# A change to a kernel

A Trainium2 kernel in Tile for eight cores. Each change is traced through the code before it is run; then its result is given, and at the end why.

## The inputs

From the reference program:

~~~python
D_MODEL = 1024
BATCH = 1
SEQ = 512
DEPTH = 2
CHUNK = 64
N_A = DEPTH // 2
N_B = DEPTH - N_A
HGRN_EXPAND = 128
HGRN_HEADS = D_MODEL // 128
HGRN_FDIM = HGRN_HEADS * HGRN_EXPAND
HGRN_VDIM = D_MODEL // HGRN_HEADS
DIFF_HEADS = D_MODEL // 128
DIFF_HEAD_DIM = D_MODEL // DIFF_HEADS // 2
Q_BLOCK = 128
REL_BUCKETS = 32
REL_MAX_DIST = 128
D_FF = 4 * D_MODEL
EPS = 1e-6
NEG_INF = -1e30
kernel_name = "yoco_hgrn2_diffattn_trunk"
_drawn_inputs = setup_float32
def setup_float32(seed: int = 0) -> dict:
    key = jax.random.key(0)
    ks = jax.random.split(key, 24)
    D = D_MODEL
    def w(k, shape, fan_in):
        return jax.random.normal(k, shape, jnp.float32) * fan_in ** -0.5
    def gain(k, shape):
        return 1.0 + 0.05 * jax.random.normal(k, shape, jnp.float32)
    return {
        "x": jax.random.normal(ks[0], (BATCH, SEQ, D), jnp.float32),
        "a_norm_pre": gain(ks[1], (N_A, D)),
        "a_norm_post": gain(ks[2], (N_A, D)),
        "a_w_in": w(ks[3], (N_A, D, 2 * HGRN_FDIM + 2 * D), D),
        "a_lb": 0.1 * jax.random.normal(ks[4], (N_A, HGRN_FDIM), jnp.float32),
        "a_gate_norm": gain(ks[5], (N_A, HGRN_VDIM)),
        "a_w_out": w(ks[6], (N_A, D, D), D),
        "kv_norm": gain(ks[7], (D,)),
        "w_kv": w(ks[8], (D, 2 * D), D),
        "b_norm_pre": gain(ks[9], (N_B, D)),
        "b_norm_post": gain(ks[10], (N_B, D)),
        "b_w_q": w(ks[11], (N_B, D, D), D),
        "b_lambda": 0.1 * jax.random.normal(ks[12], (N_B, 4, DIFF_HEAD_DIM), jnp.float32),
        "b_subln": gain(ks[13], (N_B, 2 * DIFF_HEAD_DIM)),
        "b_w_out": w(ks[14], (N_B, D, D), D),
        "rel_bias": 0.2 * jax.random.normal(ks[15], (REL_BUCKETS, 2 * DIFF_HEADS), jnp.float32),
        "mlp_norm_pre": gain(ks[16], (DEPTH, D)),
        "mlp_norm_post": gain(ks[17], (DEPTH, D)),
        "mlp_w_up": w(ks[18], (DEPTH, D, D_FF), D),
        "mlp_w_down": w(ks[19], (DEPTH, D_FF, D), D_FF),
    }
def setup_float32(seed=0):
    import zlib
    import numpy as np
    out = dict(_drawn_inputs(seed))
    spreads = {}
    factors = {'b_norm_pre': 4.135}
    for name, (base, spread) in spreads.items():
        noise = np.random.default_rng([zlib.crc32(name.encode()), seed]).standard_normal(out[name].shape)
        drawn = base * np.exp(spread * noise) if base else spread * noise
        out[name] = __import__('jax').numpy.asarray(drawn.astype(out[name].dtype))
    for name, factor in factors.items():
        out[name] = (out[name] * factor).astype(out[name].dtype)
    return out
def setup_inputs():
    return {k: jnp.asarray(v).astype(jnp.bfloat16) for k, v in setup_float32(0).items()}
~~~

## The kernel

This version passes the check below.

~~~python
import math
from contextlib import ExitStack
import numpy as np
import ml_dtypes
import concourse.bass as bass
import concourse.tile as tile
from concourse import mybir
BF = mybir.dt.bfloat16
F32 = mybir.dt.float32
U8 = mybir.dt.uint8
ACT = mybir.ActivationFunctionType
ALU = mybir.AluOpType
AX = mybir.AxisListType
ALL8 = ("core_a", "core_b", "hbm")
GROUP = [list(range(8))]
EPS = 1e-6
LAM_INIT = 0.8 - 0.6 * math.exp(-0.3 * 1)
NEG = -1e30
CHUNKS = ((0, 1), (1, 2), (2, 4), (4, 6), (6, 8))
RCHUNKS = ((0, 2), (2, 4), (4, 6), (6, 7), (7, 8))
def input_shard_spec():
    return {
        "x": (None, ALL8, None),
        "b_w_q": (None, None, ALL8),
        "mlp_w_up": (None, None, ALL8),
        "mlp_w_down": (None, ALL8, None),
        "rel_bias": (None, ALL8),
    }
def _level_masks():
    m = np.zeros((128, 7, 64), np.uint8)
    for lv in range(7):
        h = 1 << lv
        for c in range(64):
            blk = c // h
            m[blk * 2 * h: blk * 2 * h + h, lv, c] = 1
    return m.reshape(128, 7 * 64)
def _bucket_onehot():
    r = np.arange(-511, 129)
    half, max_exact = 16, 8
    ret = np.where(r > 0, half, 0)
    n = np.abs(r)
    nf = np.maximum(n, 1).astype(np.float32)
    large = max_exact + (
        np.log(nf / np.float32(max_exact)) / np.float32(math.log(128 / max_exact)) * np.float32(half - max_exact)
    ).astype(np.int32)
    large = np.minimum(large, half - 1)
    b = ret + np.where(n < max_exact, n, large)
    oh = np.zeros((32, 640), np.float32)
    oh[b, np.arange(640)] = 1.0
    return oh.astype(ml_dtypes.bfloat16)
def kernel(tc: tile.TileContext, ins: dict, outs: list) -> None:
    nc = tc.nc
    with ExitStack() as ctx:
        W = ctx.enter_context(tc.sbuf_pool(name="w", bufs=1))
        S = ctx.enter_context(tc.sbuf_pool(name="s", bufs=1))
        R = ctx.enter_context(tc.sbuf_pool(name="r", bufs=2))
        PS = ctx.enter_context(tc.psum_pool(name="ps", bufs=7))
        PW = ctx.enter_context(tc.psum_pool(name="pw", bufs=1))
        DR = ctx.enter_context(tc.tile_pool(name="dr", bufs=1, space=bass.MemoryType.DRAM))
        cnt = [0]
        cnt_ag = [0]
        def nm(p):
            cnt[0] += 1
            return f"{p}{cnt[0]}"
        last_exp = [None]
        last_h2 = [None]
        def nosync(a, b):
            tc.add_manual_dep(a.ins, b.ins.name, mybir.DependencyInfo(mybir.DependencyClass.NoSync, mybir.DependencyReason.DATA), reason="order")
        def psum(shape, dt=F32):
            return PS.tile(shape, dt, name=nm("ps"), tag="mm")
        xr = S.tile([64, 1024], BF, name="xr", tag="xr")
        nc.sync.dma_start(out=xr[:], in_=ins["x"][0, :, :])
        ident = W.tile([128, 128], BF, name="ident")
        nc.scalar.preload_act_table_set("natural_log_exp_and_others")
        nc.scalar.dma_start(out=ident[:], in_=nc.inline_tensor(np.eye(128, dtype=np.float32).astype(ml_dtypes.bfloat16), name="c_ident")[:, :])
        pid = nc.sync.partition_id()
        vr0 = S.tile([8, 128], BF, name="vr0")
        nc.sync.dma_start(out=vr0[:], in_=ins["a_norm_pre"][0, :].rearrange("(b p) -> b p", p=128))
        win = {}
        wi_v = ins["a_w_in"][0, :, :].rearrange("(k p) (a c) -> p k a c", p=128, a=4)
        def load_win(a):
            t = W.tile([128, 8, 128], BF, name=f"win{a}")
            win[a] = t
            return lambda: nc.sync.dma_start(out=t[:], in_=wi_v[:, :, a, bass.ds(pid * 128, 128)])
        def after(t, evt):
            nc.vector.tensor_copy(t, evt)
        load_win(1)()
        load_win(0)()
        win_late = [load_win(3), load_win(2)]
        vr = S.tile([67, 128], BF, name="vr")
        vecs = [
            ("a_norm_post", 0, 1), ("mlp_norm_pre", None, 2), ("mlp_norm_post", None, 2),
            ("kv_norm", None, 1), ("b_norm_pre", 0, 1), ("b_norm_post", 0, 1),
        ]
        lmask = W.tile([128, 7, 64], U8, name="lmask")
        dmask = W.tile([128, 128], U8, name="dmask")
        def load_vecs():
            nc.sync.dma_start(out=lmask[:], in_=nc.inline_tensor(_level_masks(), name="c_lmask")[:, :].rearrange("p (l c) -> p l c", l=7))
            o = 0
            for n, r, m in vecs:
                src = ins[n][r, :] if r is not None else (ins[n][:] if m == 1 else ins[n][:, :].flatten())
                nc.sync.dma_start(out=vr[o:o + 8 * m, :], in_=src.rearrange("(b p) -> b p", p=128))
                o += 8 * m
            nc.sync.dma_start(out=vr[64:65, :], in_=ins["a_gate_norm"][0:1, :])
            nc.sync.dma_start(out=vr[65:66, :], in_=ins["b_subln"][0:1, :])
            nc.sync.dma_start(out=vr[66:67, :], in_=ins["b_subln"][0:1, :])
        def square(name, k, c):
            return W.tile([128, k, c], BF, name=name, tag=name)
        def load_sq(t, ap):
            nc.sync.dma_start(out=t[:], in_=ap.rearrange("(k p) c -> p k c", p=128))
        wout_a, wout_b = square("wout_a", 8, 1024), square("wout_b", 8, 1024)
        wup = [square(f"wup{l}", 8, 512) for l in range(2)]
        wdn = [square(f"wdn{l}", 4, 1024) for l in range(2)]
        wqkv = W.tile([128, 8, 3, 128], BF, name="wqkv")
        wkv_v = ins["w_kv"][:, :].rearrange("(k p) (a c) -> p k a c", p=128, a=2)
        onehot = W.tile([32, 640], BF, name="onehot")
        relb = W.tile([32, 2], BF, name="relb")
        lamr = W.tile([128, 4, 64], BF, name="lamr")
        flip = W.tile([128, 128], BF, name="flip")
        def load_attn():
            nc.sync.dma_start(out=onehot[:], in_=nc.inline_tensor(_bucket_onehot(), name="c_onehot")[:, :])
            nc.sync.dma_start(out=relb[:], in_=ins["rel_bias"][:, :])
            nc.sync.dma_start(out=lamr[:], in_=ins["b_lambda"][:, :, :].to_broadcast([128, 4, 64]))
            nc.sync.dma_start(out=flip[:], in_=nc.inline_tensor(np.eye(128, dtype=np.float32)[::-1].copy().astype(ml_dtypes.bfloat16), name="c_flip")[:, :])
            nc.sync.dma_start(out=wqkv[:, :, 0, :], in_=ins["b_w_q"][0, :, :].rearrange("(k p) c -> p k c", p=128))
            for a in range(2):
                nc.sync.dma_start(out=wqkv[:, :, 1 + a, :], in_=wkv_v[:, :, a, bass.ds(pid * 128, 128)])
        ones1k = W.tile([128, 128], BF, name="ones1k")
        nc.vector.memset(ones1k[:], 1.0 / 1024)
        ones128 = W.tile([128, 128], BF, name="ones128")
        nc.vector.memset(ones128[:], 1.0 / 128)
        nc.gpsimd.tensor_copy(dmask[:], ident[:])
        wz = W.tile([128, 512], BF, name="wz")
        nc.gpsimd.memset(wz[:], 0.5)
        def warm(n, rhs, after_=None, cols=512):
            pw = PW.tile([128, 512], F32, name=nm("pw"), tag="pw")
            for _ in range(n):
                mm = nc.tensor.matmul(pw[:, 0:cols], lhsT=ones1k[:], rhs=rhs[:, 0:cols], start=True, stop=True)
                if after_ is not None:
                    nosync(mm, after_)
            return mm
        warm(6, wz)
        pv0 = psum([128, 8], BF)
        nc.tensor.transpose(pv0[:], vr0[:], ident[0:8, 0:8])
        gain0 = W.tile([128, 8], F32, name="gain0")
        nc.vector.tensor_copy(gain0[:], pv0[:])
        gains = W.tile([128, 67], F32, name="gains")
        G_APOST, G_PRE, G_POST, G_KV, G_BPRE, G_BPOST, G_GATE, G_SUB = 0, (8, 16), (24, 32), 40, 48, 56, 64, 65
        def gain(i):
            return gains[:, i:i + 8].unsqueeze(2).to_broadcast([128, 8, 64])
        def over_blocks(r):
            return r[:].unsqueeze(1).to_broadcast([128, 8, 64])
        def mean_sq(src, nwarm=0, ea=None, pool=None, behind=None):
            sq = R.tile([128, 8, 64], BF, name=nm("sq"), tag="sq")
            ms = psum([128, 64]) if pool is None else pool.tile([128, 64], F32, name=nm("pw"), tag="pw")
            if ea is not None:
                mm = nc.tensor.matmul(ms[:], lhsT=ident[:], rhs=ea[:], start=True, stop=False)
                nosync(mm, behind)
            b = 0
            for part in src:
                e = b + part.shape[1]
                nc.scalar.activation(sq[:, b:e, :], part, ACT.Square)
                for k in range(b, e):
                    mm = nc.tensor.matmul(ms[:], lhsT=ones1k[:], rhs=sq[:, k, :], start=(k == 0 and ea is None), stop=(k == 7))
                b = e
            if nwarm:
                warm(nwarm, sq[:].rearrange("p b t -> p (b t)"), mm)
            return ms
        def rpow(ms, e, name, bias=EPS):
            r = R.tile([128, 64], F32, name=nm(name), tag=name)
            ln = R.tile([128, 64], F32, name=nm("ln"), tag="ln")
            nc.scalar.activation(ln[:], ms[:], ACT.Ln, bias=bias)
            last_exp[0] = nc.scalar.activation(r[:], ln[:], ACT.Exp, scale=e)
            return r
        def all_gather(src, name, ch=CHUNKS, extra=None):
            g = [S.tile([128, e - b, 8, 64], BF, name=f"{name}{c}", tag=f"ag{c}_{cnt_ag[0] % 2}") for c, (b, e) in enumerate(ch)]
            cnt_ag[0] += 1
            flat = {}
            for c, (b, e) in enumerate(ch):
                v = g[c][:].rearrange("p b r t -> p b (r t)")
                for k in range(b, e):
                    flat[k] = v[:, k - b, :]
            outs_ = [t[:] for t in g]
            if extra is not None:
                outs_.append(extra[0][:])
            with tc.collective(replica_groups=GROUP, shared_outs=outs_, sems=len(outs_)) as cc:
                incs = [
                    cc.remote_dma_broadcast_einops(g[c][:], src[:, b:e, :], remote_sem=cc.sems[c], repeat="R p b t -> S p b R t")
                    for c, (b, e) in enumerate(ch)
                ]
                for c in range(len(ch)):
                    cc.wait_inc(cc.sems[c], incs[c], acquire=[g[c][:]])
                if extra is not None:
                    more = extra[1](lambda k: flat[k])
                    inc = cc.remote_dma_broadcast_einops(extra[0][:], more[:], remote_sem=cc.sems[-1], repeat="R p t -> S p R t")
                    cc.wait_inc(cc.sems[-1], inc, acquire=[extra[0][:]])
            return lambda k: flat[k], lambda k, j: flat[k][:, j * 128:(j + 1) * 128]
        xsq = R.tile([64, 1024], BF, name="xsq", tag="hw")
        xss = W.tile([64, 2], F32, name="xss")
        xc = 608
        nc.scalar.activation(xsq[:, 0:xc], xr[:, 0:xc], ACT.Square, accum_out=xss[:, 0:1])
        nc.vector.tensor_tensor(xsq[:, xc:], xr[:, xc:], xr[:, xc:], ALU.mult)
        nc.vector.reduce_sum(xss[:, 1:2], xsq[:, xc:], AX.X)
        xs = W.tile([64, 1], F32, name="xs")
        nc.vector.tensor_tensor(xs[:], xss[:, 0:1], xss[:, 1:2], ALU.add)
        nc.scalar.activation(xs[:], xs[:], ACT.Ln, bias=EPS, scale=1.0 / 1024)
        xsr = W.tile([64, 1], F32, name="xsr")
        last_exp[0] = nc.scalar.activation(xsr[:], xs[:], ACT.Exp, scale=-0.5)
        sig_tab = nc.scalar.preload_act_table(ACT.Sigmoid)
        nosync(sig_tab, last_exp[0])
        xrn = S.tile([64, 1024], BF, name="xrn")
        xn = S.tile([128, 8, 64], BF, name="xn")
        px = [psum([128, 2, 64], BF) for _ in range(4)]
        for c in range(4):
            nc.vector.tensor_scalar(xrn[:, c * 256:(c + 1) * 256], xr[:, c * 256:(c + 1) * 256], xsr[:], None, ALU.mult)
        for c in range(4):
            for b in range(2):
                xt = nc.tensor.transpose(px[c][:, b, :], xrn[:, (2 * c + b) * 128:(2 * c + b + 1) * 128], ident[0:64, 0:64])
            nc.vector.tensor_tensor(xn[:, 2 * c:2 * c + 2, :], px[c][:], gain0[:, 2 * c:2 * c + 2].unsqueeze(2).to_broadcast([128, 2, 64]), ALU.mult)
        warm(6, wz, xt)
        G, Gt = all_gather(xn, "gx", ((0, 1), (1, 3), (3, 5), (5, 8)))
        for a, ld in zip((3, 2), win_late):
            after(win[a][0:1, 0, 0:1], xn[0:1, 7, 0:1])
            ld()
        load_vecs()
        for t in (wup[0], wout_a):
            after(t[0:1, 0, 0:1], xn[0:1, 7, 0:1])
        load_sq(wup[0], ins["mlp_w_up"][0, :, :])
        load_sq(wout_a, ins["a_w_out"][0, :, :])
        pxt = psum([128, 8, 64], BF)
        for b in range(8):
            nc.tensor.transpose(pxt[:, b, :], xr[:, b * 128:(b + 1) * 128], ident[0:64, 0:64])
        hT = S.tile([128, 8, 64], F32, name="hT0")
        nc.scalar.activation(hT[:], pxt[:], ACT.Copy)
        pf, pq, pg, pvv = psum([128, 512]), psum([128, 512]), psum([128, 512]), psum([128, 4, 128])
        for k in range(8):
            for a, p in ((1, pf), (0, pq)):
                mm = nc.tensor.matmul(p[:], lhsT=win[a][:, k, :], rhs=G(k), start=(k == 0), stop=(k == 7))
        with tc.issue_after(mm.ins):
            for k in range(8):
                mm = nc.tensor.matmul(pg[:], lhsT=win[3][:, k, :], rhs=G(k), start=(k == 0), stop=(k == 7))
        T0 = S.tile([128, 512], F32, name="T0")
        QK = [S.tile([128, 2, 512], BF, name=f"QK{i}") for i in range(2)]
        sgq = S.tile([128, 512], BF, name="sgq")
        sgg = S.tile([128, 512], BF, name="sgg")
        with tc.issue_after(sig_tab.ins):
            nc.scalar.activation(T0[:], pf[:], ACT.Sigmoid)
            nc.scalar.activation(sgq[:], pq[:], ACT.Sigmoid)
            nc.scalar.activation(QK[0][:, 1, :], pf[:], ACT.Sigmoid, scale=-1.0)
            odd = lambda t: t.rearrange("p (n two) -> p n two", two=2)[:, :, 1]
            nc.scalar.activation(odd(QK[1][:, 1, :]), odd(pf[:]), ACT.Sigmoid, scale=-1.0)
            s4 = nc.scalar.activation(sgg[:], pg[:], ACT.Sigmoid)
        ln_tab = nc.scalar.preload_act_table_set("natural_log_exp_and_others")
        nosync(ln_tab, s4)
        q0 = S.tile([128, 512], BF, name="q0")
        nc.vector.tensor_tensor(q0[:], pq[:], sgq[:], ALU.mult)
        nc.vector.tensor_tensor(QK[0][:, 0, :], q0[:], T0[:], ALU.mult)
        V = S.tile([128, 4, 128], BF, name="V")
        ST = S.tile([128, 512], BF, name="ST")
        nc.gpsimd.memset(ST[:], 0.0)
        pd = psum([128, 512])
        with tc.issue_after(mm.ins):
            for j in range(4):
                c = slice(j * 128, (j + 1) * 128)
                nc.tensor.matmul(pd[:, c], lhsT=QK[0][:, 1, c], rhs=q0[:, c], start=True, stop=True)
        prev = [None, None]
        T = T0
        for lv in range(7):
            h = 1 << lv
            n = 256 // h
            X, Y = QK[lv % 2], QK[(lv + 1) % 2]
            p = psum([128, 256])
            for j in range(4):
                rhs = X[:, 0, j * 128:(j + 1) * 128].rearrange("p (n two h) -> p n two h", two=2, h=h)[:, :, 1, :]
                mm = nc.tensor.matmul(p[:, j * 64:(j + 1) * 64], lhsT=X[:, 1, j * 128:(j + 1) * 128], rhs=rhs, start=True, stop=True)
            with tc.issue_after(mm.ins):
                if lv < 4:
                    for k in range(8):
                        mv = nc.tensor.matmul(pvv[:, lv, :], lhsT=Gt(k, lv), rhs=win[2][:, k, :], start=(k == 0), stop=(k == 7))
                if lv == 4:
                    pv = psum([128, 67], BF)
                    nc.tensor.transpose(pv[:], vr[:], ident[0:67, 0:67])
            Tv = T[:].rearrange("p (n two) -> p n two", two=2)
            half = lambda t, a, two: t[:, a, :].rearrange("p (n two h) -> p n two h", two=2, h=h)[:, :, two, :]
            qu = nc.vector.tensor_tensor(half(Y, 0, 1), half(X, 0, 1), Tv[:, :, 0].unsqueeze(2).to_broadcast([128, n, h]), ALU.mult)
            nc.gpsimd.tensor_tensor(half(Y, 1, 0), half(X, 1, 0), Tv[:, :, 1].unsqueeze(2).to_broadcast([128, n, h]), ALU.mult)
            if lv < 2:
                with tc.issue_after(qu.ins):
                    nc.vector.tensor_copy(half(Y, 0, 0), half(X, 0, 0))
                    if lv:
                        nc.vector.tensor_copy(half(Y, 1, 1), half(X, 1, 1))
                cpy = None
            else:
                nc.scalar.activation(half(Y, 1, 1), half(X, 1, 1), ACT.Copy)
                cpy = nc.scalar.activation(half(Y, 0, 0), half(X, 0, 0), ACT.Copy)
            for emit, ins_ in zip(prev, (qu, cpy)):
                if emit is not None:
                    with tc.issue_after(ins_.ins):
                        emit()
            prev = [None, None]
            Tn = S.tile([128, n], F32, name=f"T{lv + 1}")
            nc.vector.tensor_tensor(Tn[:], Tv[:, :, 0], Tv[:, :, 1], ALU.mult)
            T = Tn
            if lv < 4:
                def emit(lv=lv, h=h, p=p):
                    dst = ST[:].rearrange("p (n two h) -> p n two h", two=2, h=h)[:, :, 1, :]
                    nc.vector.copy_predicated(dst, lmask_b(lmask, lv, h), p[:].rearrange("p (n h) -> p n h", h=h))
                prev = [emit, None]
            else:
                def emit(lv=lv, h=h, p=p):
                    pj = p[:].rearrange("p (j c) -> p j c", j=4)
                    sj = ST[:].rearrange("p (j t) -> p j t", j=4)
                    for b in range(64 // h):
                        rows = slice(2 * h * b, 2 * h * b + h)
                        nc.scalar.activation(sj[rows, :, 2 * h * b + h:2 * h * b + 2 * h], pj[rows, :, b * h:(b + 1) * h], ACT.Copy)
                if lv == 4:
                    with tc.issue_after(qu.ins):
                        nc.vector.copy_predicated(
                            ST[:].rearrange("p (j t) -> p j t", j=4), dmask[:].unsqueeze(1).to_broadcast([128, 4, 128]),
                            pd[:].rearrange("p (j t) -> p j t", j=4))
                prev = [None, emit]
        prev[1]()
        Q, K = Y[:, 0, :], Y[:, 1, :]
        p7 = psum([128, 2, 128])
        for b in range(2):
            nc.tensor.matmul(p7[:, b, :], lhsT=K[:, b * 256:b * 256 + 128], rhs=Q[:, b * 256 + 128:b * 256 + 256], start=True, stop=True)
        S7 = S.tile([128, 2, 128], BF, name="S7")
        nc.scalar.activation(S7[:], p7[:], ACT.Copy)
        K8 = S.tile([128, 128], BF, name="K8")
        Q8 = S.tile([128, 128], BF, name="Q8")
        nc.vector.tensor_scalar(K8[:], K[:, 0:128], T[:, 1:2], None, ALU.mult)
        nc.vector.tensor_scalar(Q8[:], Q[:, 384:512], T[:, 2:3], None, ALU.mult)
        p8 = psum([128, 2, 2, 128])
        for t, q in enumerate((Q[:, 256:384], Q8[:])):
            for j, kk in enumerate((K8[:], K[:, 128:256])):
                nc.tensor.matmul(p8[:, t, j, :], lhsT=kk, rhs=q, start=True, stop=True)
        S8 = S.tile([128, 2, 2, 128], BF, name="S8")
        nc.vector.tensor_copy(S8[:, 0], p8[:, 0])
        s8 = nc.vector.tensor_copy(S8[:, 1], p8[:, 1])
        nc.scalar.activation(V[:], pvv[:], ACT.Copy)
        nc.scalar.activation(gains[:], pv[:], ACT.Copy)
        po = [psum([128, 256]) for _ in range(2)]
        for j in range(4):
            c = slice(j * 128, (j + 1) * 128)
            mms = [(V[:, j, :], ST[:, c])]
            if j % 2:
                mms.append((V[:, j - 1, :], S7[:, j // 2, :]))
            if j >= 2:
                mms += [(V[:, i, :], S8[:, j - 2, i, :]) for i in range(2)]
            for m, (l, r) in enumerate(mms):
                mm = nc.tensor.matmul(po[j // 2][:, (j % 2) * 128:(j % 2) * 128 + 128], lhsT=l, rhs=r, start=(m == 0), stop=(m == len(mms) - 1))
        warm(3, ST, mm)
        def head_norm(o, po_, cs, gate):
            n = cs.stop - cs.start
            sq = R.tile([128, n], BF, name=nm("hsq"), tag="hsq")
            nc.scalar.activation(sq[:], po_[:], ACT.Square)
            m = psum([128, n])
            mm = nc.tensor.matmul(m[:], lhsT=ones128[:], rhs=sq[:], start=True, stop=True)
            if gate is None:
                warm(4 if cs.start == 0 else 1, wz, mm)
            else:
                warm(4, sq, mm, n)
            t = po_[:]
            if gate is None:
                r = R.tile([128, n], F32, name=nm("hr"), tag="hr")
                nc.scalar.activation(r[:], m[:], ACT.Ln, bias=EPS)
                last_exp[0] = nc.scalar.activation(r[:], r[:], ACT.Exp, scale=-0.5)
                return nc.vector.scalar_tensor_tensor(o[:].rearrange("p s t -> p (s t)")[:, cs], t, subw[:], r[:], ALU.mult, ALU.mult)
            if gate is not None:
                t_ = R.tile([128, n], F32, name=nm("hw"), tag="hw")
                nc.vector.tensor_tensor(t_[:], po_[:], gate, ALU.mult)
                t = t_[:]
            r = R.tile([128, n], F32, name=nm("hr"), tag="hr")
            nc.scalar.activation(r[:], m[:], ACT.Ln, bias=EPS)
            last_exp[0] = nc.scalar.activation(r[:], r[:], ACT.Exp, scale=-0.5)
            nc.vector.tensor_tensor(o[:].rearrange("p s t -> p (s t)")[:, cs], t, r[:], ALU.mult)
        for k in range(5, 8):
            nc.gpsimd.tensor_scalar(wup[0][:, k, :], wup[0][:, k, :], gains[:, G_PRE[0] + k:G_PRE[0] + k + 1], None, ALU.mult)
        gg = S.tile([128, 512], F32, name="gg")
        with tc.issue_after(s8.ins):
            nc.vector.scalar_tensor_tensor(gg[:], pg[:], gains[:, G_GATE:G_GATE + 1], sgg[:], ALU.mult, ALU.mult)
        oa = S.tile([128, 8, 64], BF, name="oa")
        for i, cs in enumerate((slice(0, 256), slice(256, 512))):
            head_norm(oa, po[i], cs, gg[:, cs])
        with tc.issue_after(last_exp[0].ins):
            for k in range(5):
                nc.scalar.activation(wup[0][:, k, :], wup[0][:, k, :], ACT.Copy, scale=gains[:, G_PRE[0] + k:G_PRE[0] + k + 1])
        after(wdn[0][0:1, 0, 0:1], oa[0:1, 7, 0:1])
        load_sq(wdn[0], ins["mlp_w_down"][0, :, :])
        def out_proj_and_post(o, wout, hT, g_post, name):
            r_ = S.tile([128, 8, 64], BF, name=name + "x")
            warm(3, o[:].rearrange("p s t -> p (s t)"))
            with tc.collective(replica_groups=GROUP, shared_outs=[r_[:]], sems=1) as cc:
                inc = cc.remote_dma_broadcast_einops(r_[:], o[:], remote_sem=cc.sems[0], rearrange="R p S t -> S p R t")
                cc.wait_inc(cc.sems[0], inc, acquire=[r_[:]])
            pm = [psum([128, 4, 64]) for _ in range(2)]
            for b in range(8):
                for k in range(8):
                    nc.tensor.matmul(pm[b // 4][:, b % 4, :], lhsT=wout[:, k, b * 128:(b + 1) * 128], rhs=r_[:, k, :], start=(k == 0), stop=(k == 7))
            return post(pm, g_post, hT, name)
        def post(pm, g_post, hT, name, ea=None, behind=None, mid=None):
            ms_ = mean_sq([t[:] for t in pm], 0 if mid else 8, ea, behind=behind)
            b = 0
            yw = R.tile([128, 8, 64], F32, name=nm("yw"), tag="yw")
            for t in pm:
                e = b + t.shape[1]
                nc.vector.tensor_tensor(yw[:, b:e, :], t[:], gain(g_post)[:, b:e, :], ALU.mult)
                b = e
            if mid is not None:
                mid()
            rr = rpow(ms_, -0.5, "rr", 0.0 if ea is not None else EPS)
            hb = S.tile([128, 8, 64], BF, name=name + "b")
            for b, e in CHUNKS:
                k = slice(b, e)
                ym = nc.vector.tensor_tensor(yw[:, k, :], yw[:, k, :], rr[:].unsqueeze(1).to_broadcast([128, e - b, 64]), ALU.mult)
                if b:
                    nosync(ym, ya)
                ya = nc.vector.tensor_tensor(hb[:, k, :], yw[:, k, :], hT[:, k, :], ALU.add)
            h2 = S.tile([128, 8, 64], F32, name=name + "h")
            last_h2[0] = nc.vector.tensor_tensor(h2[:], yw[:], hT[:], ALU.add)
            return hb, h2
        def mlp(hw, hT, layer, g_post, name, prep=None):
            G, _ = all_gather(hw, name + "g")
            pu = [psum([128, 512]) for _ in range(4)]
            for f, k in [(f, k) for k in range(4) for f in range(4)] + [(f, k) for f in range(4) for k in range(4, 8)]:
                mm = nc.tensor.matmul(pu[f][:], lhsT=wup[layer][:, k, f * 128:(f + 1) * 128], rhs=G(k), start=(k == 0), stop=(k == 7))
            u2 = []
            for f in range(4):
                u = R.tile([128, 512], BF, name=nm("u"), tag="u")
                relu = nc.scalar.activation(u[:], pu[f][:], ACT.Relu)
                uu = S.tile([128, 512], BF, name=f"{name}u{f}", tag=f"mu{f}")
                sqi = nc.vector.tensor_tensor(uu[:], u[:], u[:], ALU.mult)
                u2.append(uu)
            src = [S.tile([128, 8, e - b, 64], BF, name=f"{name}s{c}", tag=f"ms{c}") for c, (b, e) in enumerate(RCHUNKS)]
            dst = [S.tile([128, 8, e - b, 64], BF, name=f"{name}d{c}", tag=f"md{c}") for c, (b, e) in enumerate(RCHUNKS)]
            pdn = [psum([128, 512]) for _ in range(3)]
            evac = {}
            order = [(b, f) for b in range(2) for f in range(3)] + [(0, 3), (1, 3)] + [(b, f) for b in range(2, 8) for f in range(4)]
            acc = S.tile([128, 4, 64], F32, name=name + "acc", tag="acc")
            with tc.collective(replica_groups=GROUP, shared_outs=[t[:] for t in dst], sems=len(dst)) as cc:
                for i, (b, f) in enumerate(order):
                    if b >= len(pdn):
                        pdn.append(psum([128, 512]))
                    p = pdn[b]
                    md = nc.tensor.matmul(p[:], lhsT=wdn[layer][:, f, b * 128:(b + 1) * 128], rhs=u2[f][:], start=(f == 0), stop=(f == 3))
                    if i == 0:
                        nosync(md, mm)
                    if f == 3:
                        c = [i for i, (b0, e0) in enumerate(RCHUNKS) if b0 <= b < e0][0]
                        d = src[c][:, :, b - RCHUNKS[c][0], :]
                        pr = p[:].rearrange("p (s t) -> p s t", t=64)
                        if b % 2 == 0:
                            evac[b] = nc.vector.tensor_copy(d, pr)
                        else:
                            eact = nc.scalar.activation(d, pr, ACT.Copy)
                        if b == RCHUNKS[c][1] - 1:
                            inc = cc.remote_dma_broadcast_einops(dst[c][:], src[c][:], remote_sem=cc.sems[c], rearrange="R p S b t -> S p R b t")
                            cc.wait_inc(cc.sems[c], inc, acquire=[dst[c][:]])
                        if b == 6:
                            nosync(evac[6], evac[4])
                        if b in (4, 6):
                            c0, c1 = RCHUNKS[b // 2 - 2]
                            with tc.issue_after(evac[b].ins):
                                evac[b] = nc.vector.tensor_reduce(acc[:, c0:c1, :], dst[b // 2 - 2][:].rearrange("p s b t -> p b t s"), AX.X, ALU.add)
                    if b == 3 and f == 3 and prep is not None:
                        with tc.issue_after(md.ins), tc.issue_after(eact.ins):
                            prep[1]()
                    if b == 2 and f == 3:
                        with tc.issue_after(md.ins), tc.issue_after(relu.ins):
                            ms_ = mean_sq([hT[:, 0:4, :], hT[:, 4:8, :]])
                            mpe = R.tile([128, 64], F32, name=nm("mpe"), tag="ln")
                            nc.vector.tensor_scalar(mpe[:], ms_[:], EPS, None, ALU.add)
                            ea = R.tile([128, 64], BF, name=nm("ea"), tag="ea")
                            nc.vector.scalar_tensor_tensor(ea[:], mpe[:], EPS, mpe[:], ALU.mult, ALU.mult)
                        if prep is not None:
                            with tc.issue_after(sqi.ins):
                                prep[0]()
            warm(2, wz, md)
            py = [acc] + [psum([128, 2, 64]) for _ in range(2)]
            for c, (b, e) in enumerate(RCHUNKS):
                for s in range(8 if b >= 4 else 0):
                    sm = nc.tensor.matmul(py[b // 2 - 1][:, b % 2:b % 2 + e - b, :], lhsT=ident[:], rhs=dst[c][:, s, :, :], start=(s == 0), stop=(s == 7))
            return post(py, g_post, hT, name, ea, sm, prep and prep[2])
        strip = W.tile([128, 2, 512], BF, name="strip")
        nc.gpsimd.memset(strip[64:128, :, 448:512], NEG)
        nlam = W.tile([128, 1], F32, name="nlam")
        subw = W.tile([128, 1], F32, name="subw")
        def prep_qkv():
            for k in range(8):
                nc.vector.tensor_scalar(wqkv[:, k, 0, :], wqkv[:, k, 0, :], gains[:, G_BPRE + k:G_BPRE + k + 1], None, ALU.mult)
                nc.vector.tensor_scalar(wqkv[:, k, 1:3, :], wqkv[:, k, 1:3, :], gains[:, G_KV + k:G_KV + k + 1], None, ALU.mult)
        def prep_attn():
            tv = W.tile([2, 640], BF, name="tv")
            for c0, c1 in ((0, 512), (512, 640)):
                pt = psum([2, c1 - c0])
                nc.tensor.matmul(pt[:], lhsT=relb[:], rhs=onehot[:, c0:c1], start=True, stop=True)
                nc.vector.tensor_copy(tv[:, c0:c1], pt[:])
            tvd = DR.tile([2, 640], BF, name="tvd")
            nc.sync.dma_start(out=tvd[:], in_=tv[:])
            for p0, n in ((0, 512), (64, 448)):
                rev = bass.AP(tvd[:].tensor, tvd[:].offset + p0, [[1, 64], [640, 2], [1, n]])
                nc.sync.dma_start(out=strip[p0:p0 + 64, :, 0:n], in_=rev)
            lp = W.tile([128, 2, 64], F32, name="lp")
            lamv = lamr[:].rearrange("o (a b) d -> o a b d", b=2)
            nc.vector.tensor_tensor(lp[:], lamv[:, :, 0, :], lamv[:, :, 1, :], ALU.mult)
            ls = W.tile([128, 2], F32, name="ls")
            nc.vector.reduce_sum(ls[:], lp[:], AX.X)
            le = W.tile([128, 2], F32, name="le")
            nc.scalar.activation(le[:], ls[:], ACT.Exp)
            nc.vector.scalar_tensor_tensor(nlam[:], le[:, 1:2], LAM_INIT, le[:, 0:1], ALU.subtract, ALU.subtract)
            nc.vector.tensor_scalar(subw[:], gains[:, G_SUB:G_SUB + 1], 1.0 - LAM_INIT, None, ALU.mult)
        def prep_up1():
            for k in range(8):
                nc.vector.tensor_scalar(wup[1][:, k, :], wup[1][:, k, :], gains[:, G_PRE[1] + k:G_PRE[1] + k + 1], None, ALU.mult)
        hb1, h1 = out_proj_and_post(oa, wout_a, hT, G_APOST, "opa")
        after(wqkv[0:1, 0, :, 0:1], hb1[0:1, 5:8, 0:1])
        for t in (onehot, relb, lamr[:, 0, :], flip, wup[1][:, 0, :]):
            after(t[0:1, 0:1], hb1[0:1, 7, 0:1])
        load_attn()
        load_sq(wup[1], ins["mlp_w_up"][1, :, :])
        lg, low = {}, []
        def bias(i):
            n = 128 * (i + 1)
            for m in range(2):
                mm = nc.tensor.matmul(lg[i][m], lhsT=flip[:], rhs=strip[:, m, 512 - n:512], start=True, stop=False)
            return mm
        def bias_logits():
            for i in (3, 2):
                lg[i] = [psum([128, 128 * (i + 1)])[:] for _ in range(2)]
                mm = bias(i)
            warm(4, wz, mm)
        hb2, h2 = mlp(hb1, h1, 0, G_POST[0], "m0", (prep_qkv, prep_attn, bias_logits))
        pq, pk, pvv = psum([128, 512]), psum([128, 512]), psum([128, 4, 128])
        def qk(G, ks):
            for a, p in ((0, pq), (1, pk)):
                for k in ks:
                    mm = nc.tensor.matmul(p[:], lhsT=wqkv[:, k, a, :], rhs=G(k), start=(k == 0), stop=(k == 7))
            return mm
        def vproj(js):
            for j in js:
                for k in range(8):
                    mm = nc.tensor.matmul(pvv[:, j, :], lhsT=Gt(k, j), rhs=wqkv[:, k, 2, :], start=(k == 0), stop=(k == 7))
            return mm
        def row_scale(G):
            with tc.issue_after(qk(G, range(0, 1)).ins):
                qk(G, range(1, 2))
                return rpow(mean_sq([hb2[:, 0:4, :], hb2[:, 4:8, :]], pool=PW), -0.5, "r0")
        rg = S.tile([128, 8, 64], F32, name="rg")
        G, Gt = all_gather(hb2, "gb", extra=(rg, row_scale))
        rf = rg[:].rearrange("p r t -> p (r t)")
        for b, e in ((2, 4), (4, 6), (6, 8)):
            qk(G, range(b, e))
        v1 = vproj(range(0, 2))
        qT = S.tile([128, 512], BF, name="qT")
        kT = S.tile([128, 512], BF, name="kT")
        nc.vector.scalar_tensor_tensor(qT[:, 256:512], pq[:, 256:512], 0.125, rf[:, 256:512], ALU.mult, ALU.mult)
        kt = nc.vector.tensor_tensor(kT[:], pk[:], rf, ALU.mult)
        Vb = S.tile([128, 4, 128], BF, name="Vb")
        rcol = S.tile([128, 4], F32, name="rcol")
        def vscale(js, eng):
            for j in js:
                if eng is nc.scalar:
                    r = nc.scalar.activation(Vb[:, j, :], pvv[:, j, :], ACT.Copy, scale=rcol[:, j:j + 1])
                else:
                    r = eng.tensor_scalar(Vb[:, j, :], pvv[:, j, :], rcol[:, j:j + 1], None, ALU.mult)
            return r
        rdg = S.tile([128, 4, 128], F32, name="rdg")
        nc.gpsimd.tensor_tensor(rdg[:], rf.rearrange("p (j t) -> p j t", j=4), ident[:].unsqueeze(1).to_broadcast([128, 4, 128]), ALU.mult)
        for j in range(4):
            nc.scalar.activation(rdg[:, j, :], rdg[:, j, :], ACT.Copy, accum_out=rcol[:, j:j + 1])
        vs0 = vscale((0, 1), nc.scalar)
        pe_, l_ = {}, {}
        def logits(i):
            n = 128 * (i + 1)
            qs = slice(i * 128, (i + 1) * 128)
            if i < 2:
                lg[i] = [psum([128, n])[:] for _ in range(2)]
                bias(i)
            for m in range(2):
                hs = slice(m * 64, (m + 1) * 64)
                mm = nc.tensor.matmul(lg[i][m], lhsT=qT[hs, qs], rhs=kT[hs, 0:n], start=False, stop=True)
            return mm
        def softmax(i):
            n = 128 * (i + 1)
            nmx = S.tile([128, 2], F32, name=f"nmx{i}")
            pe = S.tile([128, 2, n], BF, name=f"pe{i}")
            l = S.tile([128, 2], F32, name=f"l{i}")
            for m in range(2):
                mx = nc.vector.tensor_reduce(nmx[:, m:m + 1], lg[i][m], AX.X, ALU.max, negate=True)
                ex = nc.scalar.activation(pe[:, m, :], lg[i][m], ACT.Exp, bias=nmx[:, m:m + 1], accum_out=l[:, m:m + 1])
            pe_[i], l_[i] = pe, l
            return mx, ex
        ob = S.tile([128, 8, 64], BF, name="ob")
        Vr = S.tile([128, 4, 128], BF, name="Vr")
        po = []
        Dg = {}
        identl = S.tile([128, 128], BF, name="identl")
        with tc.issue_after(kt.ins):
            nc.vector.scalar_tensor_tensor(qT[:, 0:256], pq[:, 0:256], 0.125, rf[:, 0:256], ALU.mult, ALU.mult)
            nc.vector.tensor_scalar(identl[:], ident[:], nlam[:], None, ALU.mult)
        def diag(i, eng=None):
            rl = S.tile([128, 2], F32, name=f"rl{i}")
            nc.vector.reciprocal(rl[:], l_[i][:])
            Dg[i] = []
            for m in range(2):
                dg = S.tile([128, 128], BF, name=f"dg{i}{m}")
                dd = (nc.vector if m else eng or nc.gpsimd).tensor_scalar(dg[:], (identl if m else ident)[:], rl[:, m:m + 1], None, ALU.mult)
                Dg[i].append(dg)
            return dd
        at_ = {}
        def pt(i, eng):
            pa = psum([128, i + 1, 128])
            for j in range(i + 1):
                for m in range(2):
                    mm = nc.tensor.matmul(pa[:, j, :], lhsT=pe_[i][:, m, j * 128:(j + 1) * 128], rhs=Dg[i][m][:], start=(m == 0), stop=(m == 1))
            at = at_[i] = S.tile([128, i + 1, 128], BF, name=f"at{i}")
            if eng is nc.vector:
                return mm, nc.vector.tensor_copy(at[:], pa[:])
            return mm, nc.scalar.activation(at[:], pa[:], ACT.Copy)
        def av(i):
            c, o = (2, 0) if i == 0 else (1, 0) if i == 1 else (0, (i - 2) * 128)
            for j in range(i + 1):
                nc.tensor.matmul(po[c][:, o:o + 128], lhsT=Vb[:, j, :], rhs=at_[i][:, j, :], start=(j == 0), stop=(j == i))
        after(wout_b[0:1, 0, 0:1], kT[0:1, 0:1])
        load_sq(wout_b, ins["b_w_out"][0, :, :])
        logits(3)
        lm = logits(2)
        with tc.issue_after(lm.ins):
            lm = vproj(range(2, 4))
        with tc.issue_after(lm.ins):
            logits(1)
            lm = logits(0)
        warm_after = lm
        po.extend([psum([128, n]) for n in (256, 128, 128)])
        with tc.issue_after(vs0.ins):
            mx, ex = softmax(3)
        mx, ex = softmax(2)
        with tc.issue_after(mx.ins):
            mx = diag(3)
        with tc.issue_after(mx.ins), tc.issue_after(ex.ins):
            mx, ex = softmax(1)
        with tc.issue_after(mx.ins), tc.issue_after(ex.ins):
            mx, ex = softmax(0)
        pt3, at3 = pt(3, nc.vector)
        nosync(at3, mx)
        warm(5, wz, pt3)
        with tc.issue_after(at3.ins):
            mx = diag(2)
        with tc.issue_after(mx.ins):
            mx = vscale((2, 3), nc.vector)
        pt2, at2 = pt(2, nc.scalar)
        nosync(at2, ex)
        with tc.issue_after(mx.ins):
            mx = diag(1, nc.vector)
        with tc.issue_after(mx.ins):
            diag(0, nc.vector)
        av(3)
        av(2)
        pt1, at1 = pt(1, nc.scalar)
        pt0, at0 = pt(0, nc.vector)
        av(1)
        av(0)
        for c, cs in ((0, slice(256, 512)), (1, slice(128, 256)), (2, slice(0, 128))):
            obi = head_norm(ob, po[c], cs, None)
        after(wdn[1][0:1, 0, 0:1], ob[0:1, 0, 0:1])
        load_sq(wdn[1], ins["mlp_w_down"][1, :, :])
        with tc.issue_after(obi.ins):
            prep_up1()
        hb3, h3 = out_proj_and_post(ob, wout_b, h2, G_BPOST, "opb")
        hb, _ = mlp(hb3, h3, 1, G_POST[1], "m1")
        pz = psum([64, 8, 128], BF)
        for b in range(8):
            nc.tensor.transpose(pz[:, b, :], hb[:, b, :], ident[:])
        oz = S.tile([64, 1024], BF, name="oz", tag="xr")
        nc.vector.tensor_copy(oz[:], pz[:].rearrange("t b d -> t (b d)"))
        oall = W.tile([64, 8, 1024], BF, name="oall", tag="wout_a")
        with tc.collective(replica_groups=GROUP, shared_outs=[oall[:]], sems=1) as cc:
            inc = cc.remote_dma_broadcast_einops(oall[:], oz[:], remote_sem=cc.sems[0], repeat="R t d -> S t R d")
            cc.wait_inc(cc.sems[0], inc, acquire=[oall[:]])
        nc.sync.dma_start(out=outs[0][0, :, :].rearrange("(r t) d -> t r d", t=64), in_=oall[:])
def lmask_b(lmask, lv, h):
    a = lmask[:, lv, :]
    return bass.AP(a.tensor, a.offset, [list(a.ap[0]), [0, 4], [1, 64]])
~~~

## The check

Each version is built for the chip and then run in the instruction-level simulator with its race detector on. The run must end, and the outputs must be finite and agree with the reference within bounds. A version can fail by a data race, a semaphore race, a deadlock, NaN or inf, wrong values, a read of memory that it has not written, or a refusal by the build. The simulator fills memory that was never written with NaN and refuses most reads of bytes that still belong to an earlier tile. Tile gives a tile its slot at its first write; tiles of one tag take their slots in the order in which the code first writes them, while other ready work may be reordered; a deadlock over slots is found when the kernel is built.

## Change 1, to the kernel above

~~~diff
--- before.py
+++ after.py
@@ -5,6 +5,8 @@
 import concourse.bass as bass
 import concourse.tile as tile
 from concourse import mybir
+from concourse.libnrt import PhysicalAddress
+from concourse.replica_groups import get_dma_mask_from_physical, logical_to_physical_core_id
 BF = mybir.dt.bfloat16
 F32 = mybir.dt.float32
 U8 = mybir.dt.uint8
@@ -239,10 +241,10 @@
         with tc.issue_after(mm.ins):
             for k in range(8):
                 mm = nc.tensor.matmul(pg[:], lhsT=win[3][:, k, :], rhs=G(k), start=(k == 0), stop=(k == 7))
-        T0 = S.tile([128, 512], F32, name="T0")
+        T0 = S.tile([128, 512], F32, name="T0", tag="T0")
         QK = [S.tile([128, 2, 512], BF, name=f"QK{i}") for i in range(2)]
-        sgq = S.tile([128, 512], BF, name="sgq")
-        sgg = S.tile([128, 512], BF, name="sgg")
+        sgq = S.tile([128, 512], BF, name="sgq", tag="sgq")
+        sgg = S.tile([128, 512], BF, name="sgg", tag="sgg")
         with tc.issue_after(sig_tab.ins):
             nc.scalar.activation(T0[:], pf[:], ACT.Sigmoid)
             nc.scalar.activation(sgq[:], pq[:], ACT.Sigmoid)
@@ -252,11 +254,11 @@
             s4 = nc.scalar.activation(sgg[:], pg[:], ACT.Sigmoid)
         ln_tab = nc.scalar.preload_act_table_set("natural_log_exp_and_others")
         nosync(ln_tab, s4)
-        q0 = S.tile([128, 512], BF, name="q0")
+        q0 = S.tile([128, 512], BF, name="q0", tag="q0")
         nc.vector.tensor_tensor(q0[:], pq[:], sgq[:], ALU.mult)
         nc.vector.tensor_tensor(QK[0][:, 0, :], q0[:], T0[:], ALU.mult)
-        V = S.tile([128, 4, 128], BF, name="V")
-        ST = S.tile([128, 512], BF, name="ST")
+        V = S.tile([128, 4, 128], BF, name="V", tag="V")
+        ST = S.tile([128, 512], BF, name="ST", tag="ST")
         nc.gpsimd.memset(ST[:], 0.0)
         pd = psum([128, 512])
         with tc.issue_after(mm.ins):
@@ -419,7 +421,66 @@
             h2 = S.tile([128, 8, 64], F32, name=name + "h")
             last_h2[0] = nc.vector.tensor_tensor(h2[:], yw[:], hT[:], ALU.add)
             return hb, h2
-        def mlp(hw, hT, layer, g_post, name, prep=None):
+        def paired(t):
+            return t.rearrange("p (h b) t -> p b h t", h=2)
+        def store(py, g_post, hT, hb, ea, behind):
+            hl = [S.tile([128, 4, 2, 64], BF, name=f"hl{i}", tag=("V", "ST")[i]) for i in range(2)]
+            nc.gpsimd.tensor_copy(hl[0][:], paired(hb[:]))
+            nc.gpsimd.tensor_tensor(hl[1][:], paired(hT[:]), hl[0][:], ALU.subtract)
+            ea2 = S.tile([128, 2, 64], BF, name="ea2")
+            nc.gpsimd.tensor_copy(ea2[:], ea[:].unsqueeze(1).to_broadcast([128, 2, 64]))
+            flat = lambda t: t.rearrange("p h t -> p (h t)")
+            ph = [psum([128, 2, 128]) for _ in range(2)]
+            for b in range(4):
+                for i, t in enumerate(hl):
+                    mm = nc.tensor.matmul(ph[b // 2][:, b % 2, :], lhsT=flat(t[:, b]), rhs=ident[:], start=(i == 0), stop=(i == 1))
+                    nosync(mm, behind)
+            hz = [S.tile([128, 2, 128], F32, name=f"hz{c}", tag=("q0", "sgq")[c]) for c in range(2)]
+            sq = S.tile([128, 8, 2, 64], BF, name="sqz", tag="T0")
+            ms = psum([128, 1])
+            nc.tensor.matmul(ms[:], lhsT=flat(ea2[:]), rhs=ident[:, 0:1], start=True, stop=False)
+            yw = S.tile([128, 4, 2, 64], BF, name="ywz", tag="sgg")
+            pz = [psum([128, 2, 128]) for _ in range(2)]
+            b = 0
+            for t in py:
+                e = b + t.shape[1]
+                nc.scalar.activation(sq[:, b:e], t[:].unsqueeze(2).to_broadcast([128, e - b, 2, 64]), ACT.Square)
+                nc.vector.tensor_tensor(yw[:, b % 4:b % 4 + e - b, b // 4, :], t[:], gain(g_post)[:, b:e, :], ALU.mult)
+                for k in range(b, e):
+                    nc.tensor.matmul(ms[:], lhsT=flat(sq[:, k]), rhs=ones1k[:, 0:1], start=False, stop=(k == 7))
+                for k in range(b, e):
+                    if k >= 4:
+                        c = (k - 4) // 2
+                        nc.tensor.matmul(pz[c][:, k % 2, :], lhsT=flat(yw[:, k - 4]), rhs=ident[:], start=True, stop=True)
+                b = e
+            for c in range(2):
+                nc.scalar.activation(hz[c][:], ph[c][:], ACT.Copy)
+            ln = S.tile([128, 1], F32, name="lnz")
+            rr = S.tile([128, 1], F32, name="rrz")
+            nc.scalar.activation(ln[:], ms[:], ACT.Ln)
+            nc.scalar.activation(rr[:], ln[:], ACT.Exp, scale=-0.5)
+            oz = [S.tile([128, 256], BF, name=f"oz{c}") for c in range(2)]
+            oall_ = W.tile([128, 2, 8, 256], BF, name="oall", tag="wout_a")
+            oall = [oall_[:, c] for c in range(2)]
+            for c in range(2):
+                nc.vector.scalar_tensor_tensor(
+                    oz[c][:], pz[c][:].rearrange("p b d -> p (b d)"), rr[:], hz[c][:].rearrange("p b d -> p (b d)"), ALU.mult, ALU.add)
+            with tc.collective(replica_groups=GROUP, shared_outs=[oall_[:]], sems=2) as cc:
+                for arm in tc.SwitchCoreId([mybir.EngineType.Pool], n=128):
+                    rank = arm.logical % 8
+                    chip = [logical_to_physical_core_id(arm.logical - rank + r) for r in range(8)]
+                    dst = PhysicalAddress.from_phys(chip[0])
+                    mask = [get_dma_mask_from_physical(p, chip[0]) for p in chip]
+                    for c in range(2):
+                        cc.remote_dma(oall[c][:, rank, :], oz[c][:], remote_sem=cc.sems[c], pid=dst.pnc, routing_id=dst.rid, dma_engine_mask=mask[rank])
+                    if rank == 0:
+                        for c in range(2):
+                            cc.wait_inc(cc.sems[c], sum(m.bit_count() for m in mask), acquire=[oall[c]])
+            ov = outs[0][0, :, :].rearrange("(r t) (h c d) -> c h t r d", t=64, h=2, c=2)
+            for c in range(2):
+                for h in range(2):
+                    nc.sync.dma_start(out=ov[c, h], in_=oall[c][h * 64:(h + 1) * 64])
+        def mlp(hw, hT, layer, g_post, name, prep=None, last=False):
             G, _ = all_gather(hw, name + "g")
             pu = [psum([128, 512]) for _ in range(4)]
             for f, k in [(f, k) for k in range(4) for f in range(4)] + [(f, k) for f in range(4) for k in range(4, 8)]:
@@ -480,6 +541,8 @@
             for c, (b, e) in enumerate(RCHUNKS):
                 for s in range(8 if b >= 4 else 0):
                     sm = nc.tensor.matmul(py[b // 2 - 1][:, b % 2:b % 2 + e - b, :], lhsT=ident[:], rhs=dst[c][:, s, :, :], start=(s == 0), stop=(s == 7))
+            if last:
+                return store(py, g_post, hT, hw, ea, sm)
             return post(py, g_post, hT, name, ea, sm, prep and prep[2])
         strip = W.tile([128, 2, 512], BF, name="strip")
         nc.gpsimd.memset(strip[64:128, :, 448:512], NEG)
@@ -667,17 +730,7 @@
         with tc.issue_after(obi.ins):
             prep_up1()
         hb3, h3 = out_proj_and_post(ob, wout_b, h2, G_BPOST, "opb")
-        hb, _ = mlp(hb3, h3, 1, G_POST[1], "m1")
-        pz = psum([64, 8, 128], BF)
-        for b in range(8):
-            nc.tensor.transpose(pz[:, b, :], hb[:, b, :], ident[:])
-        oz = S.tile([64, 1024], BF, name="oz", tag="xr")
-        nc.vector.tensor_copy(oz[:], pz[:].rearrange("t b d -> t (b d)"))
-        oall = W.tile([64, 8, 1024], BF, name="oall", tag="wout_a")
-        with tc.collective(replica_groups=GROUP, shared_outs=[oall[:]], sems=1) as cc:
-            inc = cc.remote_dma_broadcast_einops(oall[:], oz[:], remote_sem=cc.sems[0], repeat="R t d -> S t R d")
-            cc.wait_inc(cc.sems[0], inc, acquire=[oall[:]])
-        nc.sync.dma_start(out=outs[0][0, :, :].rearrange("(r t) d -> t r d", t=64), in_=oall[:])
+        mlp(hb3, h3, 1, G_POST[1], "m1", last=True)
 def lmask_b(lmask, lv, h):
     a = lmask[:, lv, :]
     return bass.AP(a.tensor, a.offset, [list(a.ap[0]), [0, 4], [1, 64]])
~~~

### Trace

1. The diff in order.
   - Imports `PhysicalAddress`, `get_dma_mask_from_physical` and `logical_to_physical_core_id`.
   - Explicit tags `T0`, `sgq`, `sgg`, `q0`, `V`, `ST` on pool S tiles whose names stay the same.
   - New `paired` and `store`: tiles `hl0/1` (tags V, ST), `ea2`, `hz0/1` (q0, sgq), `sqz` (T0), `ywz` (sgg), `lnz`, `rrz`, `oz0/1`; PSUM `ph` x2, `ms`, `pz` x2; `oall_` on tag `wout_a`; a collective with two semaphores and a `SwitchCoreId` on Pool; four output DMAs.
   - `mlp` gains `last`, and returns `store(...)` in place of `post(...)`.
   - The tail (transposes, `oz`, the broadcast collective, one output DMA) is replaced by `mlp(..., last=True)`.

2. Tag sizes per partition. `V` and `ST` are 1024 B, and `hl` [4,2,64] bf16 is 1024 B. `q0` and `sgq` are 1024 B, and `hz` [2,128] fp32 is 1024 B. `T0` is 2048 B, and `sqz` [8,2,64] bf16 is 2048 B. `sgg` is 1024 B, and `ywz` is 1024 B. `oall_` is 2·8·256·2 = 8192 B against 16384 B for `wout_a`. New space is `ea2` 256 B, `oz` 1024 B and two small columns. `m1b` (1024 B) and `m1h` (2048 B) are no longer made, so the total falls.

3. Could a reused slot wait for ever? The old readers are the layer-A products (`V`, `ST` in `po` and `warm(3, ST, mm)`), the `pd` matmuls, the DVE products (`q0`, `T0`, `sgq`) and the Pool product at level 0 (`T0`), `gg` (`sgg`), and the `opa` matmuls (`wout_a`). None depends on `store`, so each tag has a plain before and after.

4. PSUM slots. `PS` has 7 buffers. `py` holds 2 psum tiles (`acc` is SBUF). Then come `ph` 2, `ms` 1 and `pz` 2, which makes exactly 7. The earlier `pdn` tiles are freed by their copies into `src`, which need nothing from `store`. First writes in code order are `py`, `ph`, `ms`, `pz`. No cycle forms.

5. Accumulation in `ph`: for b=0, i=0 starts and i=1 stops; b=1 then starts in the same bank. The Trainium skill's PSUM page says a starting matmul clears the written-bits of the whole 2 KiB bank on its quadrants. Could b=1,i=0 slip ahead of b=0,i=1, since it needs only `hl[0]`? Tile keeps queue order between two TensorE instructions on one PSUM tile, so the first pair is closed before the second opens. `pz` uses only start-and-stop matmuls. `ms` starts with `ea2` and adds k=0..7 in its own tile.

6. Values. `paired` puts block h·4+b at [b,h]. `ph[b//2][h·64+t, b%2, p]` is therefore the residual of that block, high part plus low part. `py` trips: acc b=0,e=4 writes `yw[:,0:4,0,:]`; b=4,e=6 writes `yw[:,0:2,1,:]`; b=6,e=8 writes `yw[:,2:4,1,:]`. For k=4 the matmul reads `yw[:,0]`, both halves written, into `pz[0][:,0]`; k=7 reads `yw[:,3]` into `pz[1][:,1]`. This agrees with `ph`.

7. Row scale. `ident[:, 0:1]` selects partition 0 of `ea2`; `ea` is the same on all partitions, since it comes from the product with `ones1k`, whose elements are all 1/1024. Each k adds its 128 squares over 1024 into row h·64+t, and both h rows get the full sum because `sq` is broadcast over h. EPS is already in `ea`, so `Ln` without a bias is right.

8. Engine legality. The Pool operands `hb`, `hT`, `ea`, `hl` and `ea2` are all SBUF. `scalar_tensor_tensor` has one PSUM tensor, `pz[c]`, with `rr` and `hz` in SBUF. ACT and DVE both read `t` in one PSUM bank; Tile serializes two engines within a bank of one tensor.

9. Output layout. Column h·512 + c·256 + d: `oz[c]` row h·64+t holds blocks h·4+2c and h·4+2c+1, which start at column h·512+c·256. `ov[c, h]` is [64,8,256], and so is `oall[c][h*64:(h+1)*64]`. The shapes and order agree.

10. Who writes `oall`? The removed line was `cc.remote_dma_broadcast_einops(oall[:], oz[:], ..., repeat="R t d -> S t R d")`: every core received all eight slices, and the wait that went with it ran on every core. The new arms compute `dst = PhysicalAddress.from_phys(chip[0])`, the same destination whatever the rank. Arm rank 0 sends `oz[c]` to core 0's row 0, rank 3 to core 0's row 3, rank 7 to core 0's row 7. No arm names another destination.

11. Semaphores. On core 0, `cc.sems[c]` collects one set of increments from each of eight senders, and the wait is `sum(m.bit_count() for m in mask)` for each c separately. If each engine in a mask adds one, as the Trainium skill's DMA page says of engines that take part in a transfer, the full sum means every slice landed. c=0 and c=1 do not share a semaphore. Cores 1 to 7 have no increments and no wait, because `if rank == 0:` guards `wait_inc`.

12. Who reads `oall`? The loop `nc.sync.dma_start(out=ov[c, h], in_=oall[c][h * 64:(h + 1) * 64])` stands outside the switch and outside any rank test, so all eight cores issue it. On core 0, the bytes arrived and were acquired. On core 1, rows 0..7 of `oall` have had no write under that name. Is there another writer? `oz` is a separate tile, the collective lists only `oall_`, and no memset touches it. The first 8192 B of the slot are the first half of `wout_a`, loaded by `load_sq(wout_a, ...)`.

13. So on cores 1 to 7 the output DMA reads bytes that still belong to `wout_a`. This holds on every schedule, since nothing ever sends to those cores. The simulator refuses such a read. Were it allowed, those cores' outputs would be weights. Whether those cores' outputs are compared, and whether listing `oall_` in `shared_outs` counts as ownership there, is not settled by the printed lines.

14. Weighing. Arithmetic, banks, tags and core 0's wait hold together. The one fault met on every schedule is the unguarded read of `oall` on the seven cores that receive nothing. A pass would need only core 0's result to matter and the stale read on the others to go unreported. The forecast is a read of another tile's bytes, with wrong values as the next possibility.

Verdict before the run: it reads memory that it has not written, or goes out of bounds (chance of passing: 42 in 100).

### Result

The version read memory that it had not written, or went out of bounds.

~~~text
concourse.bass_interp.WorkerFailure: Worker process crashed during simulation: 4 (exit code 1), 7 (exit code 1), 8 (exit code 1)
Worker 4 raised RuntimeError: Attempt to read data for sbuf tensor oall_1522 (id: 212) accessed memory that's potentially conflicting with
- wout_a_129 (line 110, id: 16)
(The other workers' errors are in this exception's `raised`, and on stderr.)
~~~

## Trying a fix

Steps 10 to 13 found this fault: `chip[0]` is every arm's only destination, so worker 4's output DMA reads `oall_1522` (id 212) while its slot still holds `wout_a_129` (id 16). Each half must again be pushed to, and acquired by, every core that stores it.

~~~diff
--- before.py
+++ after.py
@@ -467,14 +467,10 @@
                     oz[c][:], pz[c][:].rearrange("p b d -> p (b d)"), rr[:], hz[c][:].rearrange("p b d -> p (b d)"), ALU.mult, ALU.add)
             with tc.collective(replica_groups=GROUP, shared_outs=[oall_[:]], sems=2) as cc:
-                for arm in tc.SwitchCoreId([mybir.EngineType.Pool], n=128):
-                    rank = arm.logical % 8
-                    chip = [logical_to_physical_core_id(arm.logical - rank + r) for r in range(8)]
-                    dst = PhysicalAddress.from_phys(chip[0])
-                    mask = [get_dma_mask_from_physical(p, chip[0]) for p in chip]
-                    for c in range(2):
-                        cc.remote_dma(oall[c][:, rank, :], oz[c][:], remote_sem=cc.sems[c], pid=dst.pnc, routing_id=dst.rid, dma_engine_mask=mask[rank])
-                    if rank == 0:
-                        for c in range(2):
-                            cc.wait_inc(cc.sems[c], sum(m.bit_count() for m in mask), acquire=[oall[c]])
+                incs = [
+                    cc.remote_dma_broadcast_einops(oall[c], oz[c][:], remote_sem=cc.sems[c], repeat="R t d -> S t R d")
+                    for c in range(2)
+                ]
+                for c in range(2):
+                    cc.wait_inc(cc.sems[c], incs[c], acquire=[oall[c]])
             ov = outs[0][0, :, :].rearrange("(r t) (h c d) -> c h t r d", t=64, h=2, c=2)
             for c in range(2):
~~~

Every core now receives eight slices of each half and acquires both before its four output DMAs, so no stale `wout_a` byte is read. The rest of `store` and the two separate semaphores stay, and no tile is added. The new risk is a broadcast into a slice of one shared tile, which the kernel does not print elsewhere. Wrong values in the new row scale or layout could also have been hidden. A pass is likelier. Chance of passing: 77 in 100.

The patched version passed the check.

The run confirms that the fault is cured: each core now receives the bytes that it stores, and the rest of `store` gave right values in the simulator; the patched version was not run on a chip. It gives up the gather to rank 0 and its switch. To keep the gather, the output DMAs could instead be limited to rank 0, if only its output counts; this was not run.

## Why change 1 failed

The rule comes from the message: most reads of a tile, this output DMA's among them, are refused where the slot's bytes still belong to an earlier tile, so a receive buffer needs a write under its own name on every core that makes such a read. Before the change, the broadcast with `repeat="R t d -> S t R d"` supplied that write on all eight cores.

On a chip the read itself is harmless: `wout_a` is valid SBUF. Ranks 1 to 7 would store old weights as their output, while rank 0 gets its eight slices and waits for them. So, not run, the objection looks like the checker's only, if just rank 0's output counts; if the others count too, their values are wrong.

The trace in hindsight. Steps 10, 12 and 13 decided it, and they hold. Step 13's doubt whether listing `oall_` in `shared_outs` counts as ownership is settled by the message: it does not. Its other doubt, whether the outputs of the seven cores are compared, stays open, because the patched version gives every core the full result.

Step 11 is loose: `wait_inc`, as called here, executes nothing by itself. Inside the arm it makes rank 0's later reads of `oall[c]` wait for the count, and reads after the switch wait for the largest count over the arms, which is what rank 0's output DMAs need. Its count also rested on a guess that each engine in a mask adds one, which the printed code does not show. The patched version takes its counts from the broadcasts, so the run does not test that guess.

Step 11 is false where it says that cores 1 to 7 have no increments and no wait. No sender raises their semaphores, but the join after the switch pads the other arms up to rank 0's total, and the output DMAs on those cores wait for that padded count. The padding writes nothing into `oall`, so the read there is refused all the same.

To carry over. When an all-to-all broadcast becomes a gather to one core, check each read of the receive buffer that all cores still issue: on the cores that receive nothing, either some line writes that buffer under its own name first, or the read has to go.
